# Hybrid attention and state-space block with gated output projection

A Trainium2 kernel in Tile, and a series of changes to it. Each change is traced through the code, then its result is given.

The first phase normalises the input and projects it, with each fp32 operand split into two parts and three matmuls per product, into keys and queries, state-space inputs and gates kept in DRAM. The second phase is one loop over t. It runs 32 attention units (8 query blocks by 4 heads) of 8 iterations each and starts one of 32 state-space groups every 7 iterations; generators `v_build`, `k_build`, `group` and `qprep` issue their work in short steps, `v_build` and `k_build` in `s5_pre`, `group` in `s5_pre` and `s5_post`, `qprep` after `s5_post`. TensorE works into PSUM, ScalarE and VectorE read PSUM, GpSimd takes SBUF-only work, and DMAs move tables and results. Semaphores follow from the data dependencies, and a tile obtains its slot only when every reader of the slot's earlier tile is done. The last phase applies GELU, the gated unit and the output projection.

## The inputs

The reference program's inputs, by name, type and shape:

~~~text
x: float32 [1, 2048, 1024]
positions: int32 [1, 2048]
pre_norm_g: float32 [1, 1024]
w_in: float32 [1, 1024, 1984]
q_norm_g: float32 [1, 256]
w_uq: float32 [1, 256, 768]
kv_norm_g: float32 [1, 128]
w_ukv: float32 [1, 128, 1024]
attn_out_g: float32 [1, 512]
s5_lam_re: float32 [1, 2, 32, 64]
s5_lam_im: float32 [1, 2, 32, 64]
s5_log_dt: float32 [1, 2, 32]
s5_b_re: float32 [1, 2, 32, 64, 16]
s5_b_im: float32 [1, 2, 32, 64, 16]
s5_c_re: float32 [1, 2, 32, 16, 64]
s5_c_im: float32 [1, 2, 32, 16, 64]
s5_d: float32 [1, 512]
w_glu: float32 [1, 512, 512]
b_glu: float32 [1, 512]
ssm_out_g: float32 [1, 512]
w_out: float32 [1, 1024, 1024]
post_norm_g: float32 [1, 1024]
~~~

## The kernel

This version passes the check below. Parts that the changes do not touch are left out, as marked.

~~~python
import math
from contextlib import ExitStack
import numpy as np
import concourse.bass as bass
import concourse.tile as tile
from concourse import mybir
from concourse.masks import make_identity
from concourse._compat import with_exitstack
F32 = mybir.dt.float32
F32R = mybir.dt.float32r
BF16 = mybir.dt.bfloat16
I32 = mybir.dt.int32
AF = mybir.ActivationFunctionType
ALU = mybir.AluOpType
AX = mybir.AxisListType
PSUM = bass.MemoryType.PSUM
DRAM = bass.MemoryType.DRAM
P = 128
SEQ = 2048
DM = 1024
KD = DM // P
NT = SEQ // P
NH = 4
QR = 256
ROPE = 64
HALF = ROPE // 2
NZ = 448
NG = 32
GH = 16
T = 16
EPS = 1e-6
SCALE = (128 + 64) ** -0.5
MAGIC = 1.5 * 2.0 ** 23
TWO_PI = 2.0 * math.pi
# ... lines 35 to 40 left out
GELU_C = math.sqrt(2.0 / math.pi)
GELU_A = 0.044715
BUDGET = 1560
MANUAL = {mybir.EngineType.PE, mybir.EngineType.Activation, mybir.EngineType.DVE, mybir.EngineType.Pool, mybir.EngineType.SP}
def f32(a):
    return a.bitcast(F32)
class Metered:
    def __init__(self, eng):
        self.eng, self.n = eng, 0
    def __getattr__(self, name):
        f = getattr(self.eng, name)
        def call(out, *a, **k):
            self.n += 60 + math.prod(out.shape[1:])
            return f(out, *a, **k)
        return call
class Scratch:
    def __init__(self, pool, shape, tag):
        self.pool, self.shape, self.tag = pool, list(shape), tag
    def __call__(self):
        n = math.prod(self.shape[1:])
        t = self.pool.tile([P, 32 if n <= 32 else 512], F32, tag=self.tag, name=self.tag)[:, :n]
        return t.rearrange("p (a b) -> p a b", b=self.shape[2]) if len(self.shape) == 3 else t
def reduce_angle(eng, sc, out, ang):
    k = sc()
    eng.tensor_scalar(k, ang, 1.0 / TWO_PI, MAGIC, ALU.mult, ALU.add)
    eng.tensor_scalar(k, k, MAGIC, None, ALU.subtract)
    yield
    eng.scalar_tensor_tensor(out, k, -PI_1, ang, ALU.mult, ALU.add)
    for c in (PI_2, PI_3, PI_4):
        yield
        eng.scalar_tensor_tensor(out, k, -c, out, ALU.mult, ALU.add)
    yield
def sincos(eng, sc, sin_out, cos_out, r):
# ... lines 74 to 80 left out
    yield
    s2 = sc()
    eng.scalar_tensor_tensor(s2, a, 1.0, r, ALU.add, ALU.mult)
    c = [(-1.0) ** n / math.factorial(2 * n) for n in range(1, 8)]
    eng.tensor_scalar(a, z, c[6], None, ALU.mult)
# ... lines 86 to 88 left out
    yield
    eng.scalar_tensor_tensor(sin_out, a, 1.0, s2, ALU.add, ALU.mult)
    yield
    eng.scalar_tensor_tensor(cos_out, s2, -0.5, s2, ALU.mult, ALU.mult)
    eng.tensor_scalar(cos_out, cos_out, 1.0, None, ALU.add)
    yield
def exp_of(eng, sc, pool, out, x):
# ... lines 96 to 107 left out
    e = pool.tile(sc.shape, I32, tag="expi", name="expi")
# ... lines 109 to 112 left out
def bc(ap, dims):
    return ap.to_broadcast(dims)
@with_exitstack
def tile_hymba(ctx, tc, x, pos, inv_freq, pre_g, w_in, q_g, w_uqT, w_uqr, kv_g, w_ukT, w_uv, attn_g,
# ... lines 117 to 120 left out
    V, A, G, PE, SP = nc.vector, nc.scalar, nc.gpsimd, nc.tensor, nc.sync
    xv = x.rearrange("(c s) d -> s c d", s=NT)
    ov = out.rearrange("(c s) d -> s c d", s=NT)
    dram = ctx.enter_context(tc.tile_pool(name="dram", bufs=1, space=DRAM))
    con = ctx.enter_context(tc.tile_pool(name="con", bufs=1))
    sm = ctx.enter_context(tc.tile_pool(name="sm", bufs=4))
    u_d = dram.tile([P, NT, 512], F32, tag="u_d", name="u_d")
    g_d = dram.tile([NT, P, 1024], F32, tag="g_d", name="g_d")
    z_d = dram.tile([NT, P, NZ], F32, tag="z_d", name="z_d")
    o_d = dram.tile([NT, P, 512], F32, tag="o_d", name="o_d")
    y_d = dram.tile([P, NT, 512], F32, tag="y_d", name="y_d")
    k_d = dram.tile([NG, GH, 33, GH], F32, tag="k_d", name="k_d")
    ident = con.tile([P, P], F32, tag="ident", name="ident")
    make_identity(nc, ident)
    nhalf = con.tile([P, 2], F32, tag="nhalf", name="nhalf")
    G.memset(nhalf, -0.5)
    kvg = con.tile([P, 1], F32, tag="kvg", name="kvg")
    kvgs = con.tile([P, 1], F32, tag="kvgs", name="kvgs")
    qg = con.tile([P, 2], F32, tag="qg", name="qg")
    qgs = con.tile([P, 2], F32, tag="qgs", name="qgs")
    preg = con.tile([P, KD], F32, tag="preg", name="preg")
    SP.dma_start(preg, pre_g)
    def small_consts():
        SP.dma_start(kvg, kv_g)
        V.tensor_scalar(kvgs, kvg, SCALE, None, ALU.mult)
        SP.dma_start(qg, q_g)
        V.tensor_scalar(qgs, qg, SCALE, None, ALU.mult)
    def rsqrt_of(ss, n, scale, eps=EPS):
        v = sm.tile([P, n], F32, tag=f"rv{n}", name="rv")
        r = sm.tile([P, n], F32, tag=f"rr{n}", name="rr")
        V.tensor_scalar(v, ss, scale, eps, ALU.mult, ALU.add)
        G.tensor_tensor(r, v, nhalf[:, :n], ALU.pow)
        return r
    def split(hi, lo, src, scale=None):
        if scale is None:
            A.activation(hi, src, AF.Copy)
            V.tensor_tensor(lo, src, f32(hi), ALU.subtract)
        else:
            A.activation(hi, src, AF.Copy, scale=scale)
            V.scalar_tensor_tensor(lo, src, scale, f32(hi), ALU.mult, ALU.subtract)
    def mm3(ps, ahi, alo, bhi, blo, first, last):
        PE.matmul(ps, ahi, bhi, start=first, stop=False)
        PE.matmul(ps, ahi, blo, start=False, stop=False)
        PE.matmul(ps, alo, bhi, start=False, stop=last)
    midp = ctx.enter_context(tc.tile_pool(name="mid", bufs=1, side="right"))
    ropec = midp.tile([P, NT, HALF], F32, tag="ropec", name="ropec")
    ropes = midp.tile([P, NT, 2, HALF], F32, tag="ropes", name="ropes")
# ... lines 168 to 173 left out
    tab_d = dram.tile([P, NG // 4, 4 * n_tab], F32, tag="tab_d", name="tab_d")
    def cmul3(eng2, out_ap, a1, b1, a2, b2, dims, tmp):
        V.tensor_tensor(out_ap, a1, b1, ALU.mult)
        eng2.tensor_tensor(tmp, a2, b2, ALU.mult)
        V.tensor_tensor(out_ap, out_ap, tmp, ALU.add)
    def build(vt, tmp, q_r, q_i, c1, c2, eng2):
        d = [P, 2, T, GH]
        v4 = vt.rearrange("p a (s h) -> p a s h", h=GH)
        t4 = tmp.rearrange("p a (s h) -> p a s h", h=GH)
        def q4(q):
            return bc(q.unsqueeze(1).unsqueeze(3), d)
        def c4(c):
            return bc(c.unsqueeze(2), d)
        cmul3(eng2, v4, q4(q_r), c4(c1), q4(q_i), c4(c2), d, t4)
    ph1, ph1a, ph1b, ph1g = ExitStack(), ExitStack(), ExitStack(), ExitStack()
    def pool(st, name, bufs, **kw):
        return st.enter_context(tc.tile_pool(name=name, bufs=bufs, reuse_waits="tile", **kw))
# ... lines 191 to 203 left out
    BLK = [("z", 0, NZ), ("u", 960, 512), ("ga", 448, 512), ("gs", 1472, 512)]
    wh, wl = {}, {}
    def load_raw(nm, c0, n, k):
        ring, tag = (stg, "st") if k % 4 == 3 else (s5t, "sc")
        raw = ring.tile([P, 512], F32, tag=tag, name=f"raw_{nm}{k}")
        SP.dma_start(raw[:, :n], w_in[k * P:(k + 1) * P, c0:c0 + n])
        return raw
    def split_w(nm, n, k, raw):
        if nm not in wh:
            wh[nm] = wp[nm].tile([P, KD, n], F32R, tag=f"wh_{nm}", name=f"wh_{nm}")
            wl[nm] = wp[nm].tile([P, KD, n], F32R, tag=f"wl_{nm}", name=f"wl_{nm}")
        split(wh[nm][:, k, :], wl[nm][:, k, :], raw[:, :n], preg[:, k:k + 1])
    def load_w(nm, c0, n, ks=range(KD)):
        for k in ks:
            split_w(nm, n, k, load_raw(nm, c0, n, k))
    def load_x(s):
        xt = xp.tile([P, DM], F32, tag="xt", name=f"xt{s}")
        SP.dma_start(xt, xv[s])
        return xt
    def norm_x(xt):
        junk = jp.tile([P, DM], BF16, tag="junk", name="junk")
        ss = sm.tile([P, 1], F32, tag="ss", name="ss")
        A.activation(junk, xt, AF.Square, accum_out=ss)
        r = rsqrt_of(ss, 1, 1.0 / DM)
        V.tensor_scalar(xt, xt, r, None, ALU.mult)
    def turn(xt):
        hh = hp.tile([P, KD, P], F32R, tag="hh", name="hh")
        hl = hp.tile([P, KD, P], F32R, tag="hl", name="hl")
        pts = []
        for j in range(2):
            pt = psT.tile([P, 4, P], F32, tag="pt", name="pt")
# ... lines 235 to 240 left out
    def gemm(nm, n, hh, hl):
        ps = psZ.tile([P, 512], F32, tag="z", name=f"z_{nm}")
        for k in range(KD):
            mm3(ps[:, :n], hh[:, k, :], hl[:, k, :], wh[nm][:, k, :], wl[nm][:, k, :], k == 0, k == KD - 1)
        return ps
    def do_z(s, hh, hl):
        ps = gemm("z", NZ, hh, hl)
        z = stg.tile([P, 512], F32, tag="st", name="zst")
        A.activation(z[:, :NZ], ps[:, :NZ], AF.Copy)
        junk = jp.tile([P, DM], BF16, tag="junk", name="junk")
        ss = sm.tile([P, 2], F32, tag="ss2", name="ss2")
        A.activation(junk[:, :256], z[:, 0:256], AF.Square, accum_out=ss[:, 0:1])
        A.activation(junk[:, 256:384], z[:, 256:384], AF.Square, accum_out=ss[:, 1:2])
        v = sm.tile([P, 2], F32, tag="rv2", name="rv")
        r = sm.tile([P, 2], F32, tag="rr2", name="rr")
# ... lines 256 to 261 left out
    def do_u(s, hh, hl):
        ps = gemm("u", 512, hh, hl)
        st = stg.tile([P, 512], F32, tag="st", name="ust")
        A.activation(st, ps, AF.Copy)
        A.dma_start(u_d[:, s, :], st)
    def do_gate(s, nm, c, hh, hl):
        ps = gemm(nm, 512, hh, hl)
        t = stg.tile([P, 512], F32, tag="tt", name="tt", bufs=2)
        A.activation(t, ps, AF.Tanh, scale=0.5)
        st = stg.tile([P, 512], F32, tag="st", name="gst")
        V.scalar_tensor_tensor(st, t, 1.0, ps, ALU.add, ALU.mult)
        G.dma_start(g_d[s, :, c:c + 512], st)
    VM = Metered(V)
    def rope_tables():
        pi = s5p.tile([P, NT], I32, tag="pi", name="pi")
        pf = s5p.tile([P, NT], F32, tag="pf", name="pf")
        SP.dma_start(pi, pos)
        V.tensor_copy(pf, pi)
        inv = s5p.tile([P, HALF], F32, tag="inv", name="inv")
# ... lines 281 to 288 left out
    def s5_params():
        e = VM
        sc = Scratch(s5t, [P, NG], "scs")
        def new(tag, m=1):
            return s5p.tile([P, NG] + ([m] if m > 1 else []), F32, tag=tag, name=tag)
        def store(nm, ap):
            o, m = F[nm]
            G.dma_start(tab_d[:, :, o:o + 4 * m], ap.rearrange("p (q g) m -> p q (g m)", g=4))
        def neg(src, m):
            t_ = Scratch(s5t, [P, NG, m], "sc")()
            e.tensor_scalar(t_, src, -1.0, None, ALU.mult)
            return t_
# ... lines 301 to 303 left out
        for d in range(2):
            SP.dma_start(ld[64 * d:64 * d + 64, :], bc(log_dt[d:d + 1, :], [64, NG]))
        e.tensor_scalar(lr, lr, -1e-4, None, ALU.min)
        dt, a, b, r1, rT = new("dt"), new("pa"), new("pb"), new("r1"), new("rT")
# ... lines 308 to 347 left out
        while n < T:
            d = [P, NG, n]
            pr, pi_ = bc(wr[:, :, n:n + 1], d), bc(wi[:, :, n:n + 1], d)
            sr, si = wr[:, :, 1:n + 1], wi[:, :, 1:n + 1]
# ... lines 352 to 361 left out
            yield
        sg = Scratch(s5t, [P, NG, GH], "sc")
        for nm, w in (("qr", wr), ("qi", wi)):
            q = sg()
# ... lines 366 to 374 left out
        idx = s5p.tile([P, 16], F32, tag="idx", name="idx")
        G.iota(idx, [[1, 16]], base=0, channel_multiplier=0, allow_small_or_imprecise_dtypes=True)
        ep_r, ep_i = new("epr"), new("epi")
        for nm, src, m in (("b", phi, 16), ("a", ph16, 8)):
            d3 = [P, NG, m]
            sp = Scratch(s5t, d3, "sc")
            hi, lo = new("hi" + nm), new("lo" + nm)
# ... lines 382 to 398 left out
            if nm == "b":
                store("bs", so)
                store("bc", co)
            else:
                store("aa3", so)
                store("aa2", co)
# ... lines 405 to 407 left out
        br, bi = new("br", GH), new("bi", GH)
        d = [P, NG, GH]
        def cm(orr, oi, ar, ai, xr_, xi_):
            ar, ai = bc(ar.unsqueeze(2), d), bc(ai.unsqueeze(2), d)
# ... lines 412 to 442 left out
        pc = psK.tile([P, 512], F32, tag="k", name="pc")
        rawn = neg(rawi, GH)
        yield from wait_steps(1)
        for g in range(NG):
            o = pc[0:GH, g * GH:(g + 1) * GH]
            PE.matmul(o, br[:, g, :], rawr[:, g, :], start=True, stop=False)
            PE.matmul(o, bi[:, g, :], rawn[:, g, :], start=False, stop=True)
        dsk = s5p.tile([GH, NG], F32, tag="dsk", name="dsk")
        SP.dma_start(dsk, s5_d)
        yield from wait_steps(2)
        cst = sg()
        d16 = [GH, NG, GH]
        e.tensor_tensor(cst[0:GH], bc(dsk.unsqueeze(2), d16), bc(ident[0:GH, 0:GH].unsqueeze(1), d16), ALU.mult)
        e.tensor_tensor(cst[0:GH], cst[0:GH], pc[0:GH, :].rearrange("p (g h) -> p g h", g=NG), ALU.add)
        G.dma_start(k_d[:, :, 16, :].rearrange("g i h -> i g h"), cst[0:GH])
        yield
# ... lines 459 to 464 left out
    def tables():
        yield from rope_tables()
        yield from s5_params()
    gen = tables()
    def wait_steps(n):
        for _ in range(n):
            VM.n += BUDGET
            yield
    def step():
        VM.n -= BUDGET
        while VM.n < 0 and next(gen, "end") != "end":
            pass
    def blocks(ss, hs):
        for f in (lambda s, h: do_z(s, *h), lambda s, h: do_u(s, *h),
                  lambda s, h: do_gate(s, "ga", 0, *h), lambda s, h: do_gate(s, "gs", 512, *h)):
            for s, h in zip(ss, hs):
                f(s, h)
                yield
    def absorbed():
        uq = [s5t.tile([P, 512], F32, tag="sc", name=f"uqT{j}") for j in range(2)]
        ukT = s5t.tile([P, 512], F32, tag="sc", name="ukT")
# ... lines 486 to 490 left out
        for k in range(2):
            pw = psZ.tile([P, 512], F32, tag="z", name="pw")
# ... lines 493 to 497 left out
        raw = stg.tile([P, 2, 256], F32, tag="st", name="rawq")
# ... lines 499 to 513 left out
    for s in range(0, NT, 2):
        last = s + 2 == NT
        nxt = []
        blk = blocks((s, s + 1), hs)
        for n in range(4 if last else 8):
            next(blk)
            if s == 0 and n == 0:
                hs.append(turn(xs[1]))
                load_w(*BLK[1])
                small_consts()
            if not last and n == 0:
                xs = [load_x(s + 2), load_x(s + 3)]
            if s == 0 and n in (1, 3):
                load_w(*BLK[2 + n // 2])
            if not last and n in (1, 2):
                norm_x(xs[n - 1])
            if n >= 6:
# ... lines 531 to 538 left out
    kT_h = kp.tile([P, SEQ], F32R, tag="kT_h", name="kT_h")
    kT_l = kp.tile([P, SEQ], F32R, tag="kT_l", name="kT_l")
    kn_h = kp.tile([P, NT, P], F32R, tag="kn_h", name="kn_h")
    kn_l = kp.tile([P, NT, P], F32R, tag="kn_l", name="kn_l")
    krS = kp.tile([P, SEQ], F32R, tag="krS", name="krS")
    wuv = kp.tile([P, 512], F32, tag="wuv", name="wuv")
    def keys(q):
        t4 = slice(4 * q, 4 * q + 4)
        c = slice(q * 512, q * 512 + 512)
        zk = stg.tile([P, 4, P], F32, tag="st", name="zk")
        zr = stg.tile([P, 4, 2, HALF], F32, tag="st", name="zr")
# ... lines 550 to 552 left out
        kr2 = stg.tile([P, 4, 2, ROPE], F32, tag="st", name="kr2")
        kab = stg.tile([P, 2, 4, 2, HALF], F32, tag="tt", name="kab", bufs=2)
# ... lines 555 to 561 left out
        pt = psT.tile([P, 512], F32, tag="pt", name="ptk")
        pr = psZ.tile([P, 512], F32, tag="z", name="ptr")
# ... lines 564 to 572 left out
    def qprep(b, ps_pool, tg):
        qo = [None] * NH
        zq = qt_p.tile([P, 2, QR], F32, tag="zq", name="zq")
        SP.dma_start(zq, z_d[2 * b:2 * b + 2, :, 0:QR].rearrange("s c d -> c s d"))
        yield
        pt = ps_pool.tile([P, 512], F32, tag=tg, name="ptq")
        for k in range(2):
            for t in range(2):
                PE.transpose(pt[:, k * 256 + t * P:k * 256 + (t + 1) * P], zq[:, t, k * P:(k + 1) * P], ident)
        zh = qt_p.tile([P, 2, 256], F32R, tag="zh", name="zh")
        zl = qt_p.tile([P, 2, 256], F32R, tag="zl", name="zl")
        zhf, zlf = (z.rearrange("p a b -> p (a b)") for z in (zh, zl))
        A.activation(zhf, pt, AF.Copy)
        yield
        V.tensor_tensor(zlf, pt, f32(zhf), ALU.subtract)
        yield
        qd = []
        def nope(h):
            qo[h] = qp.tile([P, 4, 256], F32R, tag="qo", name=f"qo{b}_{h}")
            ps = ps_pool.tile([P, 512], F32, tag=tg, name="psq")[:, 0:256]
            w = slice(h * P, (h + 1) * P)
            for k in range(2):
                mm3(ps, wab_h[:, k, w], wab_l[:, k, w], zh[:, k, :], zl[:, k, :], k == 0, k == 1)
            A.activation(qo[h][:, 0, :], ps, AF.Copy, scale=kvgs)
            yield
            V.scalar_tensor_tensor(qo[h][:, 1, :], ps, kvgs, f32(qo[h][:, 0, :]), ALU.mult, ALU.subtract)
            yield
        def rope(t):
            s = 2 * b + t
            ps = ps_pool.tile([P, 512], F32, tag=tg, name="psr")
            w = slice(t * P, (t + 1) * P)
            for k in range(2):
                mm3(ps[:, 0:256], zh[:, k, w], zl[:, k, w], wqr_h[:, k, :], wqr_l[:, k, :], k == 0, k == 1)
            yield
            pv = ps[:, 0:256].rearrange("p (h a b) -> p h a b", h=NH, a=2)
            d = [P, NH, 2, HALF]
            ta = qt_p.tile(d, F32, tag="ta", name="ta")
            tb = qt_p.tile(d, F32, tag="tb", name="tb")
            V.tensor_tensor(ta, pv, bc(ropec[:, s, :].unsqueeze(1).unsqueeze(1), d), ALU.mult)
            V.tensor_tensor(tb, pv[:, :, ::-1, :], bc(ropes[:, s, :, :].unsqueeze(1), d), ALU.mult)
            q2 = qt_p.tile([P, NH, 2, ROPE], F32, tag="qd", name="qd", bufs=2)
            d2 = [P, NH, 2, ROPE]
            G.tensor_tensor(q2, bc(ta.rearrange("p h a b -> p h (a b)").unsqueeze(2), d2),
                            bc(tb.rearrange("p h a b -> p h (a b)").unsqueeze(2), d2), ALU.add)
            qd.append(q2)
            yield
        def rope_turn(t):
            pt = ps_pool.tile([P, NH, P], F32, tag=tg, name="ptr2")
            for h in range(NH):
                PE.transpose(pt[:, h, :], qd[t][:, h].rearrange("p a b -> p (a b)"), ident)
            w = slice(t * P, (t + 1) * P)
            for h in range(NH):
                A.activation(qo[h][:, 2, w], pt[:, h, :], AF.Copy)
            yield
            for h in range(NH):
                V.tensor_tensor(qo[h][:, 3, w], pt[:, h, :], f32(qo[h][:, 2, w]), ALU.subtract)
            yield
        for p_ in (nope(0), nope(1), rope(0), rope(1), nope(2), nope(3), rope_turn(0), rope_turn(1)):
            yield from p_
        return qo
    def both(*gens):
        out, live = [None] * len(gens), list(range(len(gens)))
        while live:
            for i in list(live):
                try:
                    next(gens[i])
                except StopIteration as e:
                    out[i] = e.value
                    live.remove(i)
        return out
    def run(g, n):
        for _ in range(n):
            next(g)
# ... lines 646 to 665 left out
    wab_h = qt_p.tile([P, 2, 512], F32R, tag="wab_h", name="wab_h")
    wab_l = qt_p.tile([P, 2, 512], F32R, tag="wab_l", name="wab_l")
    wqr_h = qt_p.tile([P, 2, 256], F32R, tag="wqr_h", name="wqr_h")
    wqr_l = qt_p.tile([P, 2, 256], F32R, tag="wqr_l", name="wqr_l")
    run(ab, 1)
    q0 = qprep(0, psZ, "z")
    next(q0)
    next(blk)
# ... lines 674 to 688 left out
    def q0run():
        qo0.append((yield from q0))
    both(q0run())
    ph1.close()
    s1 = pool(s5x, "s1", 1, side="right")
    s2 = pool(s5x, "s2", 1, side="right")
    psS = pool(ph2, "psS", 2, space=PSUM)
    psP = pool(ph2, "psP", 2, space=PSUM)
    psA = pool(ph2, "psA", 1, space=PSUM)
    psQ = pool(ph2, "psQ", 1, space=PSUM)
    psM = pool(ph2, "psM", 2, space=PSUM)
    Gt = [s1.tile([P, 258], F32, tag=f"G{i}", name=f"G{i}") for i in range(2)]
    Xm = [s1.tile([P, 2, P], F32, tag=f"X{i}", name=f"X{i}") for i in range(2)]
    Bm = [s1.tile([P, 4, 2, 32], F32, tag=f"Bm{i}", name=f"Bm{i}") for i in range(2)]
    for t_ in Gt + Xm + Bm:
        G.memset(t_, 0.0)
    mask01 = s1.tile([P, 2, P], F32, tag="mask01", name="mask01")
# ... lines 706 to 709 left out
    def s5_load(q):
        tb = s1.tile([P, 4 * n_tab], F32, tag="tab", name=f"tab{q}", bufs=2)
        SP.dma_start(tb, tab_d[:, q, :])
        def fld(nm, n=1):
            o, m = F[nm]
            ap = tb[:, o:o + 4 * m * n]
            return ap.rearrange("p (r g m) -> p g r m", r=n, g=4) if n > 1 else ap.rearrange("p (g m) -> p g m", g=4)
        f = dict(qr=fld("qr"), qi=fld("qi"), bt=fld("bt0", 3), bb=fld("br", 2), ct=fld("ct0", 3), aa=fld("aa0", 4),
                 bc=fld("bc"), bs=fld("bs"), rt=fld("rt"), v=[])
        f["u"] = s1.tile([P, NT, 64], F32, tag="u4", name=f"u4_{q}", bufs=2)
        SP.dma_start(f["u"], u_d[:, :, q * 64:(q + 1) * 64])
        S5[q] = f
    def ops4(tile_, q_r, q_i, c1, c2):
        d = [P, 2, T, GH]
        def q4(q):
            return bc(q.unsqueeze(1).unsqueeze(3), d)
        def c4(c):
            return bc(c.unsqueeze(2), d)
        return tile_.rearrange("p a (s h) -> p a s h", h=GH), q4(q_r), c4(c1), q4(q_i), c4(c2)
    def two(tile_, tmp, *o):
        t4, q1, c1, q2, c2 = ops4(tile_, *o)
        V.tensor_tensor(t4, q1, c1, ALU.mult)
        G.tensor_tensor(ops4(tmp, *o)[0], q2, c2, ALU.mult)
    def v_build(q, i):
        f = S5[q]
        vt = s2.tile([P, 2, 256], F32, tag="v", name="v", bufs=5)
        tmp = s2.tile([P, 2, 256], F32, tag="tmp", name="tmp", bufs=2)
        two(vt, tmp, f["qr"][:, i, :], f["qi"][:, i, :], f["ct"][:, i, 0:2, :], f["ct"][:, i, 1:3, :])
        f["v"].append(vt)
        yield
        V.tensor_tensor(vt, vt, tmp, ALU.add)
    def k_build(q):
        f = S5[q]
        bm = Bm[q % 2]
        G.tensor_copy(bm[0:64, :, :, 0:GH], f["bb"][0:64])
        G.tensor_copy(bm[64:P, :, :, GH:32], f["bb"][64:P])
        yield
        pk = psM.tile([P, 512], F32, tag="m", name="pk")
        for i in range(4):
            for ri in range(2):
                PE.matmul(pk[32 * i:32 * i + 32, 0:256], bm[:, i, ri, :], f["v"][i][:, ri, :],
                          start=ri == 0, stop=ri == 1, tile_position=(0, 32 * i))
        ks = s2.tile([P, 256], F32, tag="ks", name="ks")
        A.activation(ks, pk[:, 0:256], AF.Copy)
        yield
        for i in range(4):
            g = 4 * q + i
            SP.dma_start(k_d[g, :, 17:33, :], ks[32 * i:32 * i + GH, :])
            SP.dma_start(k_d[g, :, 0:16, :], ks[32 * i + GH:32 * i + 32, :])
        m3 = s1.tile([P, 4, 384], F32, tag="m3", name="m3", bufs=2)
        kv = k_d[4 * q:4 * q + 4].rearrange("g i l h -> i g (l h)")
        for s8 in range(8):
            SP.dma_start(m3[s8 * GH:(s8 + 1) * GH, :, :], kv[:, :, (8 - s8) * GH:(8 - s8) * GH + 384])
        f["m3"] = m3
    def group(g):
        q, i = divmod(g, 4)
        f = S5[q]
        hs = slice(i * GH, (i + 1) * GH)
        ug = s2.tile([P, T, GH], F32, tag="ug", name="ug")
        G.tensor_copy(ug, f["u"][:, :, hs])
        wt = s2.tile([P, 2, 256], F32, tag="w", name="w")
        tmp = s2.tile([P, 2, 256], F32, tag="tmp", name="tmp", bufs=2)
        two(wt, tmp, f["qr"][:, i, ::-1], f["qi"][:, i, ::-1], f["bt"][:, i, 1:3, :], f["bt"][:, i, 0:2, :])
        yield "pre"
        yield "post"
        V.tensor_tensor(wt, wt, tmp, ALU.add)
        t3 = s2.tile([P, 3, 8, 16], F32, tag="t3", name="t3")
        t3b = s2.tile([P, 3, 8, 16], F32, tag="t3b", name="t3b")
        d = [P, 3, 8, 16]
        def b4(t):
            return bc(t[:, i, :].unsqueeze(1).unsqueeze(1), d)
        G.tensor_tensor(t3, bc(f["aa"][:, i, 1:4, :].unsqueeze(3), d), b4(f["bc"]), ALU.mult)
        G.tensor_tensor(t3b, bc(f["aa"][:, i, 0:3, :].unsqueeze(3), d), b4(f["bs"]), ALU.mult)
        yield "pre"
        pu = psM.tile([P, 512], F32, tag="m", name="pu")
        ugf = ug.rearrange("p s h -> p (s h)")
        for a in range(2):
            PE.transpose(pu[:, a * P:(a + 1) * P], ugf[:, a * P:(a + 1) * P], ident)
        ut = s2.tile([P, 256], F32, tag="ut", name="ut", bufs=2)
        A.activation(ut, pu[:, 0:256], AF.Copy)
        yield "post"
        G.tensor_tensor(t3, t3, t3b, ALU.add)
        t3 = t3.rearrange("p a b c -> p a (b c)")
        yield "pre"
        pw = psM.tile([P, 512], F32, tag="m", name="pw2")
        for ri in range(2):
            for a in range(2):
                j = ri * 2 + a
                PE.transpose(pw[:, j * P:(j + 1) * P], wt[:, ri, a * P:(a + 1) * P], ident)
        wT = s2.tile([P, 512], F32, tag="wT", name="wT")
        A.activation(wT, pw, AF.Copy)
        yield "post"
        yield "pre"
        px = psM.tile([P, 512], F32, tag="m", name="px")
        for ri in range(2):
            for a in range(2):
                j = ri * 2 + a
                PE.matmul(px[:, ri * P:(ri + 1) * P], wT[:, j * P:(j + 1) * P], ut[:, a * P:(a + 1) * P],
                          start=a == 0, stop=a == 1)
        yield "post"
        x3 = px[:, 0:256].rearrange("p (a c) -> p a c", a=2)
        d = [P, 2, P]
        co, si = bc(t3[:, 1:2, :], d), t3[:, ::-2, :]
        ta = s2.tile(d, F32, tag="ta", name="ta")
        tb = s2.tile(d, F32, tag="tb", name="tb")
        V.tensor_tensor(ta, x3, co, ALU.mult)
        V.tensor_tensor(tb, x3[:, ::-1, :], si, ALU.mult)
        d0 = s2.tile(d, F32, tag="d0", name="d0")
        A.activation(d0, mask01, AF.Copy, scale=f["rt"][:, i, :])
        yield "pre"
        yield "post"
        xm, gt = Xm[g % 2], Gt[g % 2]
        V.tensor_tensor(xm[0:64, :, 0:P - 1], ta[0:64, :, 0:P - 1], tb[0:64, :, 0:P - 1], ALU.add)
        V.tensor_tensor(xm[64:P, :, 1:P], ta[64:P, :, 1:P], tb[64:P, :, 1:P], ALU.add)
        yield "pre"
        yield "post"
        xf = xm.rearrange("p a c -> p (a c)")
        df = d0.rearrange("p a c -> p (a c)")
        V.tensor_tensor_scan(gt[0:64, 2:258], df[0:64, :], xf[0:64, :], 0.0, ALU.mult, ALU.add)
        V.tensor_tensor_scan(gt[64:P, 0:256][:, ::-1], df[64:P, ::-1], xf[64:P, ::-1], 0.0, ALU.mult, ALU.add)
        yield "pre"
        yield "post"
        g3 = gt[:, 1:257].rearrange("p (a c) -> p a c", a=2)
        hc = s2.tile(d, F32, tag="hc", name="hc")
        tb2 = s2.tile(d, F32, tag="tb2", name="tb2")
        V.tensor_tensor(hc, g3, co, ALU.mult)
        V.tensor_tensor(tb2, g3[:, ::-1, :], si, ALU.mult)
        V.tensor_tensor(hc, hc, tb2, ALU.subtract)
        yield "pre"
        yield "post"
        yield "pre"
        py = psM.tile([P, 512], F32, tag="m", name="py")
        m, vt = f["m3"][:, i, :], f["v"][i]
        PE.matmul(py[:, 0:256], ut[:, 0:P], m[:, 128:384], start=True, stop=False)
        PE.matmul(py[:, 0:256], ut[:, P:256], m[:, 0:256], start=False, stop=False)
        PE.matmul(py[:, 0:256], hc[:, 0, :], vt[:, 0, :], start=False, stop=False)
        PE.matmul(py[:, 0:256], hc[:, 1, :], vt[:, 1, :], start=False, stop=True)
        if i == 0:
            f["y"] = s1.tile([P, NT, 64], F32, tag="y4", name=f"y4_{q}")
        A.activation(f["y"][:, :, hs], py[:, 0:256].rearrange("p (s h) -> p s h", h=GH), AF.Copy)
        if i == 3:
            SP.dma_start(y_d[:, :, q * 64:(q + 1) * 64], f["y"])
        yield "end"
    PERIOD, S5_0 = 7, 6
    live, extra = [], []
    def s5_pre(t):
        if t == -1:
            s5_load(0)
        if 0 <= t < 4:
            extra.append(v_build(0, t))
        if t == 4:
            extra.append(k_build(0))
        g, o = divmod(t - S5_0, PERIOD)
        if 0 <= g < NG:
            q, i = divmod(g, 4)
            if o == 0:
                live.append(group(g))
                if i == 0 and q < 7:
                    s5_load(q + 1)
            if q < 7 and o == 2:
                extra.append(v_build(q + 1, i))
            if q < 7 and i == 3 and o == 4:
                extra.append(k_build(q + 1))
        for x_ in list(extra):
            if next(x_, "end") == "end":
                extra.remove(x_)
        for x_ in live:
            next(x_)
    def s5_post(t):
        for x_ in list(live):
            if next(x_) == "end":
                live.remove(x_)
    def scores(qo, st, i):
        qt, kb = i % 2, i // 2
        w = slice(qt * P, (qt + 1) * P)
        c = slice(kb * 512, (kb + 1) * 512)
        ps = psS.tile([P, 512], F32, tag="s", name="sc")
        PE.matmul(ps, qo[:, 0, w], kT_h[:, c], start=True, stop=False)
        PE.matmul(ps, qo[:, 0, w], kT_l[:, c], start=False, stop=False)
        PE.matmul(ps, qo[:, 1, w], kT_h[:, c], start=False, stop=False)
# ... lines 890 to 893 left out
    def expo(st, i):
        qt, kb = i % 2, i // 2
        e = ep.tile([P, 512], F32, tag="e", name="e")
        A.activation(e, st.pop("s"), AF.Exp, bias=st["nm"][:, qt, kb:kb + 1], accum_out=st["L"][:, qt, kb:kb + 1])
        st["e"][qt, kb] = e
    def stats(st):
        nm, L = st["nm"], st["L"]
        d = [P, 2, 4]
        m = sm.tile([P, 2], F32, tag="m", name="m")
        V.tensor_reduce(m, nm, AX.X, ALU.min)
        f = sm.tile(d, F32, tag="f", name="f")
# ... lines 905 to 909 left out
        t = sm.tile([P, 2], F32, tag="lt", name="lt")
# ... lines 911 to 914 left out
    def norm(st, i):
        qt, kb = i % 2, i // 2
        e = st["e"][qt, kb]
        A.activation(e, e, AF.Copy, scale=st["f"][:, qt, kb:kb + 1])
    def transp(st, j):
        pt = psP.tile([P, 2, 2, P], F32, tag="p", name="pt2")
# ... lines 921 to 925 left out
        hi = pp.tile([P, 512], F32R, tag="phi", name="phi")
        lo = pp.tile([P, 512], F32R, tag="plo", name="plo")
# ... lines 928 to 931 left out
    def av(st, j):
        if j == 0:
            st["av"] = psA.tile([P, 256], F32, tag="av", name="av")
# ... lines 935 to 942 left out
        if j == 7:
            st["avs"] = op.tile([P, 256], F32, tag="avs", name="avs")
            A.activation(st["avs"], st["av"], AF.Copy)
    def unit_out(b, h, st):
        a = st["avs"]
        ps = psQ.tile([P, 512], F32, tag="q", name="po")
        for qt in range(2):
            PE.matmul(ps[:, qt * P:(qt + 1) * P], a[:, qt * P:(qt + 1) * P], wuv[:, h * P:(h + 1) * P], start=True, stop=True)
        o = op.tile([P, 2, P], F32, tag="o", name="o")
        A.activation(o, ps[:, 0:256].rearrange("p (a b) -> p a b", a=2), AF.Copy)
        SP.dma_start(o_d[2 * b:2 * b + 2, :, h * P:(h + 1) * P].rearrange("s c d -> c s d"), o)
    wo_h, wo_l, W3 = {}, {}, {}
    NEARLY = 7
    LD = 5
    def wout(pool, raws, k):
        wo_h[k] = pool.tile([P, DM], F32R, tag=f"woh{k}", name=f"woh{k}")
        wo_l[k] = pool.tile([P, DM], F32R, tag=f"wol{k}", name=f"wol{k}")
        raw = raws.tile([P, DM], F32, tag="raw", name="raw")
        SP.dma_start(raw, w_out[k * P:(k + 1) * P, :])
        split(wo_h[k], wo_l[k], raw, W3["ga"][:, k:k + 1])
    def out_weights():
        wp3 = ctx.enter_context(tc.tile_pool(name="wp3", bufs=1, side="right", reuse_waits="tile"))
        rawp = ctx.enter_context(tc.tile_pool(name="rawp", bufs=2, side="right", reuse_waits="tile"))
        ga = wp3.tile([P, KD], F32, tag="ga", name="ga")
        SP.dma_start(ga[:, 0:4], attn_g)
        SP.dma_start(ga[:, 4:8], ssm_g)
        V.tensor_scalar(ga[:, 0:4], ga[:, 0:4], 0.5, None, ALU.mult)
        V.tensor_scalar(ga[:, 4:8], ga[:, 4:8], 0.125, None, ALU.mult)
        halfc = wp3.tile([P, 1], F32, tag="halfc", name="halfc")
        G.memset(halfc, 0.5)
        bglu = wp3.tile([P, 512], F32, tag="bglu", name="bglu")
        SP.dma_start(bglu, bc(b_glu, [P, 512]))
        postg = wp3.tile([P, DM], F32, tag="postg", name="postg")
        SP.dma_start(postg, bc(post_g, [P, DM]))
        wg_h = wp3.tile([P, 4, 512], F32R, tag="wg_h", name="wg_h")
        wg_l = wp3.tile([P, 4, 512], F32R, tag="wg_l", name="wg_l")
        W3.update(ga=ga, bglu=bglu, postg=postg, wg_h=wg_h, wg_l=wg_l, rawp=rawp)
        for k in range(4):
            raw = rawp.tile([P, DM], F32, tag="raw", name="raw")
            SP.dma_start(raw[:, 0:512], w_glu[k * P:(k + 1) * P, :])
            split(wg_h[:, k, :], wg_l[:, k, :], raw[:, 0:512], halfc)
            yield
        for k in range(NEARLY):
            wout(wp3, rawp, k)
            yield
    units = [(b, h) for b in range(8) for h in range(NH)]
    NU = len(units)
    qo = {0: qo0[0]}
    sts = {}
    late, qb, qdone = None, None, None
    NLAG, LAG, AVLAG = 9, 11, 1
    QSTEPS = {0, 1, 2, 5, 6, 7, 8, 9, 10, 13, 14, 17, 18, 21, 22, 23, 24, 25, 26, 27}
    s5_pre(-1)
    for t in range(8 * NU + LAG + AVLAG + 2):
        n, i = divmod(t, 8)
        if n >= 1 and i == 0 and n - 1 < NU:
            run(sts[n - 1]["stats"], 1)
        m, j = divmod(t - NLAG, 8)
        if 0 <= m < NU:
            norm(sts[m], j)
        s5_pre(t)
        if n < NU:
            b, h = units[n]
            if i == 0:
                sts[n] = dict(e={}, p={}, nm=sm.tile([P, 2, 4], F32, tag="nm", name="nm"),
                              L=sm.tile([P, 2, 4], F32, tag="L", name="L"))
            scores(qo[b][h], sts[n], i)
        m, j = divmod(t - LAG, 8)
        lo = transp(sts[m], j) if 0 <= m < NU else None
        if n < NU:
            expo(sts[n], i)
            if i == 7:
                sts[n]["stats"] = stats(sts[n])
                run(sts[n]["stats"], 1)
        if lo is not None:
            V.tensor_tensor(lo[0], lo[1], f32(lo[2]), ALU.subtract)
        m, j = divmod(t - LAG - AVLAG, 8)
        if 0 <= m < NU:
            av(sts[m], j)
        m, j = divmod(t - LAG - AVLAG - 1, 8)
        if 0 <= m < NU and j == 7:
            unit_out(*units[m], sts.pop(m))
        s5_post(t)
        if n < NU and b + 1 < 8:
            k = 8 * h + i
            if k == 0:
                qb = qprep(b + 1, psQ, "q")
            if k in QSTEPS:
                try:
                    next(qb)
                except StopIteration as e_:
                    qo[b + 1] = e_.value
                    qb = None
        if n < NU and h == NH - 1 and i == 7:
            assert b == 7 or b + 1 in qo
            qo.pop(b)
        if late is None and t >= S5_0 + PERIOD * NG + 3 and b == 7:
            s5x.close()
            ph2q.close()
            late = out_weights()
        if late is not None and i % 2 == 1:
            next(late, None)
    for _ in late:
        pass
    ph2.close()
    wp4 = ctx.enter_context(tc.tile_pool(name="wp4", bufs=1, reuse_waits="tile"))
    ld = ctx.enter_context(tc.tile_pool(name="ld", bufs=LD, reuse_waits="tile"))
    tp = ctx.enter_context(tc.tile_pool(name="tp", bufs=2, reuse_waits="tile"))
    ps3 = ctx.enter_context(tc.tile_pool(name="ps3", bufs=4, space=PSUM, reuse_waits="tile"))
    psO = ctx.enter_context(tc.tile_pool(name="psO", bufs=2, space=PSUM, reuse_waits="tile"))
    bglu, postg, wg_h, wg_l = (W3[n] for n in ("bglu", "postg", "wg_h", "wg_l"))
    for k in range(NEARLY, KD):
        wout(wp4, W3["rawp"], k)
    def turned(src, n, tag):
        pts = []
        for j in range(n // 4):
            pt = ps3.tile([P, 4, P], F32, tag="t", name="t")
# ... lines 1060 to 1062 left out
        hi = tp.tile([P, n, P], F32R, tag=tag + "h", name=tag + "h")
        lo = tp.tile([P, n, P], F32R, tag=tag + "l", name=tag + "l")
# ... lines 1065 to 1067 left out
    def load(s):
        m = dict(s=s)
        for nm, n, src in (("y", 512, y_d[:, s, :]), ("o", 512, o_d[s]), ("g", DM, g_d[s]), ("x", DM, xv[s])):
            m[nm] = ld.tile([P, n], F32, tag=nm, name=nm)
            SP.dma_start(m[nm], src)
        return m
    def gelu(m):
        y = m["y"]
        t = tp.tile([P, 512], F32, tag="t", name="t")
        A.activation(t, y, AF.Square)
        V.tensor_scalar(t, t, GELU_A, 1.0, ALU.mult, ALU.add)
        V.tensor_tensor(t, t, y, ALU.mult)
        A.activation(t, t, AF.Tanh, scale=GELU_C)
        yield
        V.scalar_tensor_tensor(y, t, 1.0, y, ALU.add, ALU.mult)
        yield
    def glu(m):
        pg = ps3.tile([P, 512], F32, tag="t", name="pg")
        for k in range(4):
            mm3(pg, m["yh"][:, k, :], m["yl"][:, k, :], wg_h[:, k, :], wg_l[:, k, :], k == 0, k == 3)
        m["pg"] = pg
    def glu2(m):
        y, o, g = m["y"], m["o"], m["g"]
        ss = sm.tile([P, 2], F32, tag="ss2", name="ss2")
        v = tp.tile([P, 512], F32, tag="v", name="v")
        j = tp.tile([P, 512], BF16, tag="jk", name="jk")
# ... lines 1094 to 1098 left out
        j2 = tp.tile([P, 512], BF16, tag="jk", name="jk2")
# ... lines 1100 to 1105 left out
    def wout_mm(m, j):
        if j == 0:
            m["po"] = psO.tile([P, DM], F32, tag="o", name="po")
        c = slice(j * 512, (j + 1) * 512)
        for k in range(KD):
            mm3(m["po"][:, c], m["ah"][:, k, :], m["al"][:, k, :], wo_h[k][:, c], wo_l[k][:, c], k == 0, k == KD - 1)
    def post(m):
        sq = tp.tile([P, DM], BF16, tag="sq", name="sq", bufs=1)
        s_ = sm.tile([P, 1], F32, tag="ss", name="ss")
# ... lines 1115 to 1117 left out
        res = tp.tile([P, DM], F32, tag="res", name="res")
# ... lines 1119 to 1123 left out
    def stage(g):
        if g is not None:
            next(g)
    ms = {0: load(0), 1: load(1)}
    for n in range(NT + 3):
        m0, m1, m2, m3_ = (ms.get(n - k) if 0 <= n - k < NT else None for k in range(4))
        if m1:
            glu(m1)
        p_ = post(m3_) if m3_ else None
        g0 = gelu(m0) if m0 else None
        g1 = glu2(m1) if m1 else None
        stage(p_)
        stage(g0)
# ... lines 1137 to 1153 left out
_OUTS = [((SEQ, DM), "float32")]
def layout(i):
# ... lines 1156 to 1159 left out
    return {
# ... lines 1161 to 1171 left out
        "attn_g": c(i["attn_out_g"][0].reshape(4, P).T),
        "lam_re": c(i["s5_lam_re"][0].transpose(0, 2, 1).reshape(P, NG)),
        "lam_im": c(i["s5_lam_im"][0].transpose(0, 2, 1).reshape(P, NG)),
        "log_dt": c(i["s5_log_dt"][0]),
        "b_re": c(i["s5_b_re"][0].transpose(0, 2, 1, 3).reshape(P, NG, GH)),
        "b_im": c(i["s5_b_im"][0].transpose(0, 2, 1, 3).reshape(P, NG, GH)),
        "c_re": c(i["s5_c_re"][0].transpose(0, 3, 1, 2).reshape(P, NG, GH)),
        "c_im": c(i["s5_c_im"][0].transpose(0, 3, 1, 2).reshape(P, NG, GH)),
        "s5_d": c(i["s5_d"][0].reshape(NG, GH).T),
        "w_glu": c(i["w_glu"][0]),
        "b_glu": c(i["b_glu"][0].reshape(1, 512)),
# ... lines 1183 to 1186 left out
def build(nc, arrays, dbg=None):
    args = [nc.dram_tensor(f"in_{k}_dram", a.shape, mybir.dt.from_np(a.dtype), kind="ExternalInput").ap()
            for k, a in arrays.items()]
    outs = [nc.dram_tensor(f"out_{i}_dram", shape, mybir.dt.from_np(np.dtype(dtype)), kind="ExternalOutput").ap()
            for i, (shape, dtype) in enumerate(_OUTS)]
    with tile.TileContext(nc) as tc:
        tile_hymba(tc, *args, *outs, dbg=dbg)
def kernel(**inputs):
    import concourse.bacc as _bacc
    from concourse.bass_utils import run_bass_kernel_spmd as _run
    arrays = layout({k: np.asarray(v) for k, v in inputs.items()})
    nc = _bacc.Bacc("TRN2", target_bir_lowering=False, num_devices=1)
    build(nc, arrays)
    r = _run(nc, [{f"in_{k}_dram": a for k, a in arrays.items()}], core_ids=[0])
    return r.results[0]["out_0_dram"].reshape(1, SEQ, DM)
~~~

## The check

Each version is built for the chip and then run in the instruction-level simulator with its race detector on. The run must end, and the outputs must be finite and agree with the reference within bounds. A version can fail by a data race (a PSUM bank conflict among them), a semaphore race, a deadlock, NaN or inf, wrong values, a read of memory that it has not written, or a refusal by the build. The simulator fills memory that was never written with NaN and refuses most reads of bytes that still belong to an earlier tile. Tile gives a tile its slot at its first write; tiles of one tag take their slots in the order in which the code first writes them, while other ready work may be reordered; a deadlock over slots is found when the kernel is built.

## Change 1, to the kernel above

~~~diff
--- before.py
+++ after.py
@@ -732,7 +732,7 @@
         G.tensor_tensor(ops4(tmp, *o)[0], q2, c2, ALU.mult)
     def v_build(q, i):
         f = S5[q]
-        vt = s2.tile([P, 2, 256], F32, tag="v", name="v", bufs=5)
+        vt = s2.tile([P, 2, 256], F32, tag="v", name="v", bufs=6)
         tmp = s2.tile([P, 2, 256], F32, tag="tmp", name="tmp", bufs=2)
         two(vt, tmp, f["qr"][:, i, :], f["qi"][:, i, :], f["ct"][:, i, 0:2, :], f["ct"][:, i, 1:3, :])
         f["v"].append(vt)
@@ -772,8 +772,10 @@
         two(wt, tmp, f["qr"][:, i, ::-1], f["qi"][:, i, ::-1], f["bt"][:, i, 1:3, :], f["bt"][:, i, 0:2, :])
         yield "pre"
         yield "post"
-        V.tensor_tensor(wt, wt, tmp, ALU.add)
-        t3 = s2.tile([P, 3, 8, 16], F32, tag="t3", name="t3")
+        G.tensor_tensor(wt, wt, tmp, ALU.add)
+        yield "pre"
+        yield "post"
+        t3 = s2.tile([P, 3, 8, 16], F32, tag="t3", name="t3", bufs=2)
         t3b = s2.tile([P, 3, 8, 16], F32, tag="t3b", name="t3b")
         d = [P, 3, 8, 16]
         def b4(t):
@@ -823,6 +825,8 @@
         V.tensor_tensor(xm[64:P, :, 1:P], ta[64:P, :, 1:P], tb[64:P, :, 1:P], ALU.add)
         yield "pre"
         yield "post"
+        yield "pre"
+        yield "post"
         xf = xm.rearrange("p a c -> p (a c)")
         df = d0.rearrange("p a c -> p (a c)")
         V.tensor_tensor_scan(gt[0:64, 2:258], df[0:64, :], xf[0:64, :], 0.0, ALU.mult, ALU.add)
@@ -866,9 +870,9 @@
                 live.append(group(g))
                 if i == 0 and q < 7:
                     s5_load(q + 1)
-            if q < 7 and o == 2:
+            if q < 7 and o == 3:
                 extra.append(v_build(q + 1, i))
-            if q < 7 and i == 3 and o == 4:
+            if q < 7 and i == 3 and o == 5:
                 extra.append(k_build(q + 1))
         for x_ in list(extra):
             if next(x_, "end") == "end":
~~~

The change gives `v` six slots and `t3` two, moves the `wt` addition to GpSimd with a step after it, delays the scans one step, and starts `v_build` and `k_build` one step later. Two things are to be checked: whether every reused `v` slot has had its last `py` read, and whether the last group's `py` and `y_d` store are issued before `s5x.close()`.

Group g starts at t = 6 + 7g. The step after the `wt` addition and the step before the scans put the `hc` work at offset 9 and `py` at offset 10. The `v` tile with running number g + 4 is first written at offset 3 of group g, and with six slots it follows tile g − 2. The `py` of group g − 2 is issued at offset 10 of its own group, which is offset 3 of group g − 1, seven iterations before that write. Its `hc` was issued on Vector one iteration earlier still, so nothing the release needs stands behind the write. Tiles g − 1 to g + 3 still await their `py` then; with the new one that makes six.

Group 31 starts at t = 223. Its `py` and, since i is 3, its `y_d` store are issued at t = 233. The condition `t >= S5_0 + PERIOD * NG + 3` first holds at 6 + 224 + 3 = 233, where n is 29 and `b` is 7. `s5_post(t)` stands above that test in the loop body, so both are issued before `s5x.close()`.

Verdict: it passes the check.

Result: the version passed the check.

## Change 2, on top of change 1

~~~diff
--- before.py
+++ after.py
@@ -732,12 +732,12 @@
         G.tensor_tensor(ops4(tmp, *o)[0], q2, c2, ALU.mult)
     def v_build(q, i):
         f = S5[q]
-        vt = s2.tile([P, 2, 256], F32, tag="v", name="v", bufs=6)
+        vt = s2.tile([P, 2, 256], F32, tag="v", name="v", bufs=5)
         tmp = s2.tile([P, 2, 256], F32, tag="tmp", name="tmp", bufs=2)
         two(vt, tmp, f["qr"][:, i, :], f["qi"][:, i, :], f["ct"][:, i, 0:2, :], f["ct"][:, i, 1:3, :])
         f["v"].append(vt)
         yield
-        V.tensor_tensor(vt, vt, tmp, ALU.add)
+        G.tensor_tensor(vt, vt, tmp, ALU.add)
     def k_build(q):
         f = S5[q]
         bm = Bm[q % 2]
@@ -838,6 +838,8 @@
         tb2 = s2.tile(d, F32, tag="tb2", name="tb2")
         V.tensor_tensor(hc, g3, co, ALU.mult)
         V.tensor_tensor(tb2, g3[:, ::-1, :], si, ALU.mult)
+        yield "pre"
+        yield "post"
         V.tensor_tensor(hc, hc, tb2, ALU.subtract)
         yield "pre"
         yield "post"
@@ -995,7 +997,7 @@
     sts = {}
     late, qb, qdone = None, None, None
     NLAG, LAG, AVLAG = 9, 11, 1
-    QSTEPS = {0, 1, 2, 5, 6, 7, 8, 9, 10, 13, 14, 17, 18, 21, 22, 23, 24, 25, 26, 27}
+    QOFF = {0, 1, 4, 5, 6}
     s5_pre(-1)
     for t in range(8 * NU + LAG + AVLAG + 2):
         n, i = divmod(t, 8)
@@ -1031,7 +1033,7 @@
             k = 8 * h + i
             if k == 0:
                 qb = qprep(b + 1, psQ, "q")
-            if k in QSTEPS:
+            if qb and (t - S5_0) % PERIOD in QOFF:
                 try:
                     next(qb)
                 except StopIteration as e_:
@@ -1040,7 +1042,7 @@
         if n < NU and h == NH - 1 and i == 7:
             assert b == 7 or b + 1 in qo
             qo.pop(b)
-        if late is None and t >= S5_0 + PERIOD * NG + 3 and b == 7:
+        if late is None and t >= S5_0 + PERIOD * NG + 5 and b == 7:
             s5x.close()
             ph2q.close()
             late = out_weights()
~~~

The change returns `v` to five slots, adds `vt` on GpSimd, delays the `hc` subtraction one step, paces `qprep` by `QOFF`, and closes `s5x` later. Two things are to be checked: whether `v_build` can obtain a `v` slot given when `py` last reads the old tile, and whether `unit_out` and `qprep` can share the single `psQ` slot without a circular wait.

Group 0 starts at t = 6. With the added step its `hc` products fall at offset 9, the subtraction at 10 and `py` at 11: t = 15, 16 and 17. The four tiles of `v_build(0, i)` and the one of `v_build(1, 0)`, written at t = 9, hold all five `v` slots. `v_build(1, 1)` issues its Vector product at t = 13 + 3 = 16, and `s5_pre` runs `extra` before `live`.

The product therefore stands ahead of group 0's subtraction on Vector, whose queue the Trainium skill's PSUM page calls strict FIFO. It waits for the slot that `py` of group 0 would free. `py` waits for `hc`, and `hc` waits for the subtraction behind the product. The circle is closed with no slot free.

`qprep(2)` is resumed at t = 32, 33, 34 and 35; the fourth writes `psq`. Offsets 2 and 3 are absent from `QOFF`, so Vector's read comes at t = 38, while `unit_out` asks for the one `psQ` slot at t = 36. That is a second fault, but t = 16 comes twenty iterations sooner.

Verdict: it deadlocks.

Result: the version deadlocked.

~~~text
DeadlockException: Deadlock detected!
Tile v_3898 (needed by I-3900, InstTensorTensor from kernel.py::731) is waiting for a slot of tag 'v' (without tag= or offset=, a tile's tag is its name) of pool 's2' (bufs=5); all of that tag's slots are held by v_3477, v_3495, v_3509, v_3523, v_3673.
If the tiles on a line above must be live at the same time, raise bufs= for their tag or give some of them another tag.
  line 1205, in kernel: build(nc, arrays)
  line 1198, in build: with tile.TileContext(nc) as tc:
~~~

## Change 3, on top of change 1

~~~diff
--- before.py
+++ after.py
@@ -772,10 +772,8 @@
         two(wt, tmp, f["qr"][:, i, ::-1], f["qi"][:, i, ::-1], f["bt"][:, i, 1:3, :], f["bt"][:, i, 0:2, :])
         yield "pre"
         yield "post"
-        G.tensor_tensor(wt, wt, tmp, ALU.add)
-        yield "pre"
-        yield "post"
-        t3 = s2.tile([P, 3, 8, 16], F32, tag="t3", name="t3", bufs=2)
+        V.tensor_tensor(wt, wt, tmp, ALU.add)
+        t3 = s2.tile([P, 3, 8, 16], F32, tag="t3", name="t3")
         t3b = s2.tile([P, 3, 8, 16], F32, tag="t3b", name="t3b")
         d = [P, 3, 8, 16]
         def b4(t):
@@ -838,6 +836,8 @@
         tb2 = s2.tile(d, F32, tag="tb2", name="tb2")
         V.tensor_tensor(hc, g3, co, ALU.mult)
         V.tensor_tensor(tb2, g3[:, ::-1, :], si, ALU.mult)
+        yield "pre"
+        yield "post"
         V.tensor_tensor(hc, hc, tb2, ALU.subtract)
         yield "pre"
         yield "post"
@@ -995,7 +995,7 @@
     sts = {}
     late, qb, qdone = None, None, None
     NLAG, LAG, AVLAG = 9, 11, 1
-    QSTEPS = {0, 1, 2, 5, 6, 7, 8, 9, 10, 13, 14, 17, 18, 21, 22, 23, 24, 25, 26, 27}
+    QOFF = {0, 1, 2, 4, 5, 6}
     s5_pre(-1)
     for t in range(8 * NU + LAG + AVLAG + 2):
         n, i = divmod(t, 8)
@@ -1030,8 +1030,10 @@
         if n < NU and b + 1 < 8:
             k = 8 * h + i
             if k == 0:
-                qb = qprep(b + 1, psQ, "q")
-            if k in QSTEPS:
+                qb, qn = qprep(b + 1, psQ, "q"), 0
+            held = qn > 0 and qn % 2 == 0
+            if qb and (held if i == 3 else (t - S5_0) % PERIOD in QOFF):
+                qn += 1
                 try:
                     next(qb)
                 except StopIteration as e_:
@@ -1040,7 +1042,7 @@
         if n < NU and h == NH - 1 and i == 7:
             assert b == 7 or b + 1 in qo
             qo.pop(b)
-        if late is None and t >= S5_0 + PERIOD * NG + 3 and b == 7:
+        if late is None and t >= S5_0 + PERIOD * NG + 5 and b == 7:
             s5x.close()
             ph2q.close()
             late = out_weights()
~~~

The change restores the Vector `wt` addition and single `t3` slot, delays the `hc` subtraction, paces `qprep` by `QOFF` with a `held` rule at `i == 3`, and closes `s5x` later. Two things are to be checked: whether no `qprep` tile in `psQ` awaits a read when `unit_out` writes `po`, and whether `t3` is rewritten only after the previous group's `hc` products.

`qprep` opens a `psQ` tile at each even resumption from 2 to 18, and the odd one after it issues the last Vector read; resumption 1 only loads `zq`, and the twentieth returns. `unit_out` runs when t − 13 leaves 7 modulo 8, which is i = 4, above the `qprep` block. At i = 3 a resumption happens only if `held`: `qn` is even and positive, and the step issues the outstanding read. If `qn` is 0 or odd, no tile is open and none is opened. So every `qprep` tile opened before `po` has its last read issued before `po`, and `A.activation(o, ...)` reads `po` in the same call. A block's 32 iterations lose at most five to offset 3 and four to i = 3, so the twenty resumptions fit before the assertion on `b + 1 in qo`.

Group g writes `t3` at offset 1. Its `hc` and `tb2` products come at offset 8, the iteration in which group g + 1 writes its own `t3`. `live` holds group g first, so both reads precede the write. They read `gt` and the old `t3`, nothing behind that write; the delayed subtraction reads `hc` and `tb2` alone.

The `v` tile written at offset 3 of group g follows tile g − 2, whose `py` was issued seven iterations earlier.

Verdict: it passes the check.

Result: the version passed the check.

## Change 4, on top of change 1

~~~diff
--- before.py
+++ after.py
@@ -737,7 +737,7 @@
         two(vt, tmp, f["qr"][:, i, :], f["qi"][:, i, :], f["ct"][:, i, 0:2, :], f["ct"][:, i, 1:3, :])
         f["v"].append(vt)
         yield
-        V.tensor_tensor(vt, vt, tmp, ALU.add)
+        G.tensor_tensor(vt, vt, tmp, ALU.add)
     def k_build(q):
         f = S5[q]
         bm = Bm[q % 2]
@@ -772,10 +772,8 @@
         two(wt, tmp, f["qr"][:, i, ::-1], f["qi"][:, i, ::-1], f["bt"][:, i, 1:3, :], f["bt"][:, i, 0:2, :])
         yield "pre"
         yield "post"
-        G.tensor_tensor(wt, wt, tmp, ALU.add)
-        yield "pre"
-        yield "post"
-        t3 = s2.tile([P, 3, 8, 16], F32, tag="t3", name="t3", bufs=2)
+        V.tensor_tensor(wt, wt, tmp, ALU.add)
+        t3 = s2.tile([P, 3, 8, 16], F32, tag="t3", name="t3")
         t3b = s2.tile([P, 3, 8, 16], F32, tag="t3b", name="t3b")
         d = [P, 3, 8, 16]
         def b4(t):
@@ -838,6 +836,8 @@
         tb2 = s2.tile(d, F32, tag="tb2", name="tb2")
         V.tensor_tensor(hc, g3, co, ALU.mult)
         V.tensor_tensor(tb2, g3[:, ::-1, :], si, ALU.mult)
+        yield "pre"
+        yield "post"
         V.tensor_tensor(hc, hc, tb2, ALU.subtract)
         yield "pre"
         yield "post"
@@ -995,7 +995,7 @@
     sts = {}
     late, qb, qdone = None, None, None
     NLAG, LAG, AVLAG = 9, 11, 1
-    QSTEPS = {0, 1, 2, 5, 6, 7, 8, 9, 10, 13, 14, 17, 18, 21, 22, 23, 24, 25, 26, 27}
+    QOFF = {0, 1, 4, 5, 6}
     s5_pre(-1)
     for t in range(8 * NU + LAG + AVLAG + 2):
         n, i = divmod(t, 8)
@@ -1031,7 +1031,7 @@
             k = 8 * h + i
             if k == 0:
                 qb = qprep(b + 1, psQ, "q")
-            if k in QSTEPS:
+            if qb and (t - S5_0) % PERIOD in QOFF:
                 try:
                     next(qb)
                 except StopIteration as e_:
~~~

The change adds `vt` on GpSimd, restores the Vector `wt` addition and single `t3` slot, delays the `hc` subtraction, and paces `qprep` by `QOFF`. Two things are to be checked: whether `po` and the `qprep` tiles can take turns in the single `psQ` slot without a circular wait, and whether the last group's `py` and `y_d` store are issued before `s5x.close()`.

`qprep(2)` starts at t = 32. The offsets (t − 6) mod 7 at t = 32 to 35 are 5, 6, 0 and 1, all in `QOFF`, so the fourth resumption writes `psq` of `nope(0)` at t = 35. Offsets 2 and 3 are skipped; the Vector read of `psq` is issued at t = 38. `unit_out` writes `po` at t = 36, and `psQ` has one slot.

`po` waits for that read. On Vector the read stands behind `V.tensor_tensor(ta, x3, co, ALU.mult)` of group 4, which `s5_pre` issues at t = 34 + 4 = 38, ahead of the `qprep` block. That product needs `px`, issued on TensorE at t = 37, behind `po`; the Trainium skill's TensorE page has matmuls start in program order. `po` waits for the read, the read for `ta`, `ta` for `px`, `px` for `po`. GpSimd then stops at `t3` of group 5 at t = 42, since group 4's `hc` products never run.

Group 31 issues `py` and the `y_d` store at t = 223 + 10 = 233, in `s5_post`, ahead of the close test that first holds at 233. That order is right.

Verdict: it deadlocks.

Result: the version deadlocked.

~~~text
DeadlockException: Deadlock detected!
Tile po_4737 (needed by I-4738, InstMatmult from kernel.py::954) is waiting for a slot of tag 'q' of pool 'psQ' (bufs=1); all of that tag's slots are held by psq_4701.
Tile t3_4944 (needed by I-4946, InstTensorTensor from kernel.py::781) is waiting for a slot of tag 't3' (without tag= or offset=, a tile's tag is its name) of pool 's2' (bufs=1); all of that tag's slots are held by t3_4665.
If the tiles on a line above must be live at the same time, raise bufs= for their tag or give some of them another tag.
  line 1203, in kernel: build(nc, arrays)
  line 1196, in build: with tile.TileContext(nc) as tc:
~~~

## Change 5, on top of change 3

~~~diff
--- before.py
+++ after.py
@@ -732,12 +732,12 @@
         G.tensor_tensor(ops4(tmp, *o)[0], q2, c2, ALU.mult)
     def v_build(q, i):
         f = S5[q]
-        vt = s2.tile([P, 2, 256], F32, tag="v", name="v", bufs=6)
+        vt = s2.tile([P, 2, 256], F32, tag="v", name="v", bufs=5)
         tmp = s2.tile([P, 2, 256], F32, tag="tmp", name="tmp", bufs=2)
         two(vt, tmp, f["qr"][:, i, :], f["qi"][:, i, :], f["ct"][:, i, 0:2, :], f["ct"][:, i, 1:3, :])
         f["v"].append(vt)
         yield
-        V.tensor_tensor(vt, vt, tmp, ALU.add)
+        G.tensor_tensor(vt, vt, tmp, ALU.add)
     def k_build(q):
         f = S5[q]
         bm = Bm[q % 2]
@@ -772,8 +772,10 @@
         two(wt, tmp, f["qr"][:, i, ::-1], f["qi"][:, i, ::-1], f["bt"][:, i, 1:3, :], f["bt"][:, i, 0:2, :])
         yield "pre"
         yield "post"
-        V.tensor_tensor(wt, wt, tmp, ALU.add)
-        t3 = s2.tile([P, 3, 8, 16], F32, tag="t3", name="t3")
+        G.tensor_tensor(wt, wt, tmp, ALU.add)
+        yield "pre"
+        yield "post"
+        t3 = s2.tile([P, 3, 8, 16], F32, tag="t3", name="t3", bufs=2)
         t3b = s2.tile([P, 3, 8, 16], F32, tag="t3b", name="t3b")
         d = [P, 3, 8, 16]
         def b4(t):
~~~

The change cuts `v` to five slots, moves the `vt` and `wt` additions to GpSimd, adds a step after the latter, and gives `t3` two slots. Two things are to be checked: whether `k_build` reads each `vt` only after its GpSimd addition, and whether `v_build` can obtain a `v` slot given the step at which `py` last reads the old tile.

For quad q + 1 the last `v_build` issues its products at offset 3 of group 4q + 3 and `G.tensor_tensor(vt, vt, tmp, ALU.add)` at offset 4. `k_build` is appended at offset 5, and its second resumption issues the `pk` matmuls at offset 6. For quad 0 the last addition is at t = 4 and `pk` at t = 5. Each `pk` read follows the addition and depends on it, so this place holds.

The step after the `wt` addition moves group 0's `hc` products to t = 15, its subtraction to t = 16 and `py` to t = 17. Five `v` slots are held by quad 0's four tiles and by `v_build(1, 0)`, written at t = 9. `v_build(1, 1)` issues its Vector product at t = 16, in `extra`, ahead of `live` and so ahead of the subtraction.

That product needs the slot of group 0's tile, which `py` has yet to read. `py` needs `hc`, and the subtraction that completes it is queued behind the product on Vector, a strict FIFO in the Trainium skill's PSUM page. Each of the three waits for the next, and no slot is free.

Verdict: it deadlocks.

Result: the version deadlocked.

~~~text
DeadlockException: Deadlock detected!
Tile v_3908 (needed by I-3910, InstTensorTensor from kernel.py::731) is waiting for a slot of tag 'v' (without tag= or offset=, a tile's tag is its name) of pool 's2' (bufs=5); all of that tag's slots are held by v_3477, v_3495, v_3517, v_3531, v_3681.
If the tiles on a line above must be live at the same time, raise bufs= for their tag or give some of them another tag.
  line 1207, in kernel: build(nc, arrays)
  line 1200, in build: with tile.TileContext(nc) as tc:
~~~

## Change 6, on top of change 3

~~~diff
--- before.py
+++ after.py
@@ -737,7 +737,7 @@
         two(vt, tmp, f["qr"][:, i, :], f["qi"][:, i, :], f["ct"][:, i, 0:2, :], f["ct"][:, i, 1:3, :])
         f["v"].append(vt)
         yield
-        V.tensor_tensor(vt, vt, tmp, ALU.add)
+        G.tensor_tensor(vt, vt, tmp, ALU.add)
     def k_build(q):
         f = S5[q]
         bm = Bm[q % 2]
@@ -772,8 +772,10 @@
         two(wt, tmp, f["qr"][:, i, ::-1], f["qi"][:, i, ::-1], f["bt"][:, i, 1:3, :], f["bt"][:, i, 0:2, :])
         yield "pre"
         yield "post"
-        V.tensor_tensor(wt, wt, tmp, ALU.add)
-        t3 = s2.tile([P, 3, 8, 16], F32, tag="t3", name="t3")
+        G.tensor_tensor(wt, wt, tmp, ALU.add)
+        yield "pre"
+        yield "post"
+        t3 = s2.tile([P, 3, 8, 16], F32, tag="t3", name="t3", bufs=2)
         t3b = s2.tile([P, 3, 8, 16], F32, tag="t3b", name="t3b")
         d = [P, 3, 8, 16]
         def b4(t):
@@ -870,9 +872,9 @@
                 live.append(group(g))
                 if i == 0 and q < 7:
                     s5_load(q + 1)
-            if q < 7 and o == 3:
+            if q < 7 and o == 2:
                 extra.append(v_build(q + 1, i))
-            if q < 7 and i == 3 and o == 5:
+            if q < 7 and i == 3 and o == 4:
                 extra.append(k_build(q + 1))
         for x_ in list(extra):
             if next(x_, "end") == "end":
~~~

The change moves the `vt` and `wt` additions to GpSimd, adds a step after the latter, gives `t3` two slots, and starts `v_build` and `k_build` one step earlier. Two things are to be checked: whether six `v` slots cover every tile that `py` has yet to read when `v_build` writes, and whether `k_build`'s `pk` matmuls follow the addition of all four `vt` tiles.

Group g starts at t = 6 + 7g; its `hc` subtraction falls at offset 10 and `py` at offset 11, which is offset 4 of group g + 1. The `v` tile numbered g + 4 is first written at offset 2 of group g. Tiles g − 1 to g + 3 still await a `py` there, five in all, and the sixth slot belonged to tile g − 2. Its `py` was issued five iterations before the write. The first reuse is tile 6 at t = 22, against group 0's subtraction at t = 16 and `py` at t = 17, so the Vector write waits for nothing queued behind it. Group 31 issues its `py` at t = 234, before the close test first holds at 235.

The last `v_build` of quad q + 1 issues its products at offset 2 of group 4q + 3 and the GpSimd addition at offset 3; the other three additions came 7, 14 and 21 iterations earlier. `k_build` is appended at offset 4 and issues `pk` at offset 5. For quad 0 the last addition is at t = 4 and `pk` at t = 5. The matmuls read the added `vt`, so a semaphore holds TensorE until GpSimd has finished each one.

Verdict: it passes the check.

Result: the version passed the check.

## Change 7, on top of change 3

~~~diff
--- before.py
+++ after.py
@@ -737,7 +737,7 @@
         two(vt, tmp, f["qr"][:, i, :], f["qi"][:, i, :], f["ct"][:, i, 0:2, :], f["ct"][:, i, 1:3, :])
         f["v"].append(vt)
         yield
-        V.tensor_tensor(vt, vt, tmp, ALU.add)
+        G.tensor_tensor(vt, vt, tmp, ALU.add)
     def k_build(q):
         f = S5[q]
         bm = Bm[q % 2]
@@ -772,8 +772,10 @@
         two(wt, tmp, f["qr"][:, i, ::-1], f["qi"][:, i, ::-1], f["bt"][:, i, 1:3, :], f["bt"][:, i, 0:2, :])
         yield "pre"
         yield "post"
-        V.tensor_tensor(wt, wt, tmp, ALU.add)
-        t3 = s2.tile([P, 3, 8, 16], F32, tag="t3", name="t3")
+        G.tensor_tensor(wt, wt, tmp, ALU.add)
+        yield "pre"
+        yield "post"
+        t3 = s2.tile([P, 3, 8, 16], F32, tag="t3", name="t3", bufs=2)
         t3b = s2.tile([P, 3, 8, 16], F32, tag="t3b", name="t3b")
         d = [P, 3, 8, 16]
         def b4(t):
@@ -995,7 +997,7 @@
     sts = {}
     late, qb, qdone = None, None, None
     NLAG, LAG, AVLAG = 9, 11, 1
-    QOFF = {0, 1, 2, 4, 5, 6}
+    QOFF = {0, 1, 4, 5, 6}
     s5_pre(-1)
     for t in range(8 * NU + LAG + AVLAG + 2):
         n, i = divmod(t, 8)
~~~

The change moves the `vt` and `wt` additions to GpSimd, adds a step after the latter, gives `t3` two slots, and removes offset 2 from `QOFF`. Two things are to be checked: whether every `qprep` receives all its resumptions before the assertion on `b + 1 in qo`, and whether six `v` slots suffice until `py` last reads each old tile.

`qprep` has 19 yields: three at the front, two in each of four `nope`, two `rope` and two `rope_turn`. It therefore needs 20 resumptions, and the assertion runs at k = 31, below the `qprep` block. Outside i = 3 an iteration resumes it unless (t − 6) mod 7 is 2 or 3; at i = 3 only `held` does. Blocks `b` = 0 to 6 begin at offsets 1, 5, 2, 6, 3, 0 and 4, and counting through each gives the twentieth resumption at k = 28, 24, 30, 26, 26, 26 and 25. The slowest, `b` = 2, loses k = 0, 1, 7, 8, 14, 15, 21, 22, 28 and 29, is not held at k = 3, and is held at 11, 19 and 27. It ends at k = 30, so `b + 1 in qo` is true every time. At i = 3 `held` still issues any outstanding read of a `psQ` tile before `unit_out` writes `po`.

With the step after the `wt` addition, `py` falls at offset 11 of its group. Tile g + 4 is written at offset 3 of group g and follows tile g − 2, whose `py` was issued at offset 4 of group g − 1, six iterations earlier. Five tiles that still await their `py` and the new one fill six slots. Group 31 issues its `py` at t = 234, before the close test first holds at 235.

Verdict: it passes the check.

Result: the version passed the check.
